# A change to a kernel

A Trainium2 kernel in Tile. Each change is traced through the code before it is run; then its result is given, and at the end why.

## The inputs

From the reference program:

~~~python
D_MODEL = 2048
BATCH = 1
SEQ = 256
DEPTH = 1
DEC_BATCH = 8
DEC_SEQ = 4
PAST_LEN = 2048
PAGE_SIZE = 128
GDN_HEADS = 8
GDN_DK = 128
GDN_DV = 128
GDN_WIDTH = GDN_HEADS * GDN_DV
CONV_WIDTH = 4
CONV_CH = GDN_HEADS * (2 * GDN_DK + GDN_DV)
RET_HEADS = 8
RET_DK = 128
RET_DV = 128
RET_QK = RET_HEADS * RET_DK
RET_WIDTH = RET_HEADS * RET_DV
MIX_WIDTH = GDN_WIDTH + RET_WIDTH
N_IN = CONV_CH + GDN_WIDTH + 2 * GDN_HEADS + 2 * RET_QK + 2 * RET_WIDTH
A_COL_START = CONV_CH + GDN_WIDTH + GDN_HEADS
DECAY_PROJ_SCALE = 0.1
D_FF = 5632
MACARON_WEIGHT = 0.5
N_ADA = 9
CHUNK = 64
ROPE_BASE = 10000.0
NORM_EPS = 1e-6
L2_EPS = 1e-6
kernel_name = "hymba_gdn_retention_macaron_adaln_step"
_first_inputs = setup_inputs
_narrow_inputs = setup_inputs
~~~

The reference program's inputs, by name, type and shape:

~~~text
x_prompt: float32 [1, 256, 2048]
x_sample: float32 [8, 4, 2048]
state_gdn: float32 [1, 8, 8, 128, 128]
state_conv: float32 [1, 8, 3, 3072]
state_ret: float32 [1, 8, 8, 128, 128]
c_prompt: float32 [1, 2048]
c_sample: float32 [8, 2048]
w_ada: float32 [1, 2048, 18432]
b_ada: float32 [1, 18432]
norm_ffn1: float32 [1, 2048]
w1_gate: float32 [1, 2048, 5632]
w1_up: float32 [1, 2048, 5632]
w1_down: float32 [1, 5632, 2048]
norm_mix: float32 [1, 2048]
w_in: float32 [1, 2048, 8208]
conv_w: float32 [1, 4, 3072]
a_log: float32 [1, 8]
dt_bias: float32 [1, 8]
gdn_norm_w: float32 [1, 128]
ret_gn_w: float32 [1, 1024]
ret_gn_b: float32 [1, 1024]
w_out: float32 [1, 2048, 2048]
norm_ffn2: float32 [1, 2048]
w2_gate: float32 [1, 2048, 5632]
w2_up: float32 [1, 2048, 5632]
w2_down: float32 [1, 5632, 2048]
w_ada_final: float32 [2048, 4096]
b_ada_final: float32 [4096]
norm_final: float32 [2048]
~~~

## The kernel

This version passes the check below. Parts that the changes do not touch are left out, as marked.

~~~python
from contextlib import ExitStack, nullcontext
import numpy as np
import concourse.bacc as bacc
import concourse.bass as bass
import concourse.tile as tile
from concourse import bass_utils, mybir
F32 = mybir.dt.float32
F32R = mybir.dt.float32r
AF = mybir.ActivationFunctionType
ALU = mybir.AluOpType
AX = mybir.AxisListType
PSUM = bass.MemoryType.PSUM
P = 128
D = 2048
NC = D // P
SEQ = 256
NB = 8
NTS = 4
NS = NB * NTS
T = SEQ + NS
DFF = 5632
NF = DFF // P
H = 8
HG = 4
GK = 11
GQ = 16
NG = NF // GK
R3 = 3 * NS
# ... lines 29 to 33 left out
def constants():
# ... lines 35 to 51 left out
    hh = r // NS
# ... lines 53 to 55 left out
    c["bsel"] = 1.0 * ((r % NS // NTS)[:, None] == np.arange(NB)[None, :])
# ... lines 57 to 67 left out
    for g in range(2):
        lgr = lg[g * HG + hh]
        dts.append(np.where((row <= col) & blk, np.exp(rel * lgr[:, None]), 0.0) * sc)
# ... lines 71 to 76 left out
    c["rep"] = 1.0 * (row % NS == np.arange(3 * NS)[None, :] % NS)
# ... lines 78 to 85 left out
CW = _o
# ... lines 87 to 93 left out
PW = _o
PW0 = NC * 9 + 15 * NC
LG = [float(np.log1p(-(2.0 ** (-5.0 - h)))) for h in range(H)]
class Clock:
    def __init__(self, tc):
# ... lines 99 to 101 left out
        self.done, self.read, self.slots = {}, {}, {}
# ... lines 103 to 105 left out
        self.last = 0.0
    def sync(self):
        ins = self.tc.nc.cur_bb.bb.instructions
        for k in range(self.seen, len(ins)):
            self.one(ins[k])
        self.seen = len(ins)
    def slot(self, t):
        if t.name not in self.done:
            names = self.slots.setdefault(t.tag, [])
            names.append(t.name)
            self.done[t.name] = 0.0
            self.read[t.name] = self.freed(t.tag, t.tag_meta.bufs + 1)
    def freed(self, tag, bufs):
        names = self.slots.get(tag, [])
        return max(self.read[names[-bufs]], self.done[names[-bufs]]) if len(names) >= bufs else 0.0
    def one(self, i):
        aps = [x for x in list(i.outs) + list(i.ins) if hasattr(x, "bass_ap")]
        aps = [x for x in aps if getattr(x.bass_ap.tensor, "tag_meta", None) is not None]
        nout = len([x for x in i.outs if x in aps])
        dense = "Matmult" in type(i).__name__ and aps[0].bass_ap.tensor.name.startswith("acc")
        if "Matmult" in type(i).__name__ and self.tight and not dense:
            self.tc.add_manual_dep(i, self.dense.name, mybir.DependencyInfo(
                mybir.DependencyClass.NoSync, mybir.DependencyReason.DATA), reason="behind the dense matmul")
        if dense:
            self.dense = i
        for x in aps:
            self.slot(x.bass_ap.tensor)
        size = lambda x: int(np.prod([n for _, n in list(x.ap)[1:]]))
        use = [(x.bass_ap.tensor.name, size(x), k < nout) for k, x in enumerate(aps)
               if x.bass_ap.tensor.name not in self.fixed]
        if not use:
# ... lines 137 to 143 stand in the diff
            d = 0.012 + n / 2400 if aps[1].dtype == F32R else 2 * max(0.111, 0.012 + n / 1200)
            self.pe = max(self.pe, ready) + d
            end = self.pe + 0.2
        else:
            n = max(n for _, n, _ in use)
            if getattr(i, "op", None) == ALU.pow:
                d = 0.55 + 0.1 * n
            else:
                a, b = RATE.get(str(i.engine).split(".")[-1], RATE["Pool"])
                d = a + b * n
            end = self.place(self.busy.setdefault(str(i.engine), []), ready, d) + d + 0.08
            self.last = max(self.last, end)
        for n, _, out in use:
            t = self.done if out else self.read
            t[n] = max(t[n], end)
    def place(self, busy, ready, d):
        while busy and busy[0][1] < self.pe - 30:
            busy.pop(0)
        t, at = ready, len(busy)
        for k, (a, b) in enumerate(busy):
            if t + d <= a:
                at = k
# ... lines 166 to 169 left out
class Side:
    def __init__(self, clock):
        self.tasks = []
        self.slot = 0
        self.clock = clock
        self.bank = None
    def add(self, gen, *tiles):
        self.clock.sync()
        self.tasks.append([max([self.clock.done[t.tensor.name] + SLACK for t in tiles] + [0.0]), gen])
    def pump(self, force=False):
# ... lines 180 to 184 left out
            self.slot += 1
            if self.slot % EVERY:
                return
        else:
            c.pe = max(c.pe, min(t[0] for t in self.tasks))
        n = 0
        for t in list(self.tasks):
            if t[0] <= c.pe and n < MOST and (force or c.freed(self.bank, 4) <= c.pe):
                n += 1
                c.last = 0.0
                try:
                    w = next(t[1])
                    c.sync()
                    t[0] = max(c.last + SLACK, c.pe + SLOT * (w or 1))
                except StopIteration:
                    self.tasks.remove(t)
                    c.sync()
    def drain(self):
        while self.tasks:
            self.pump(True)
SLOT = 0.4
SLACK = 0.3
# ... lines 207 to 212 stand in the diff
WPV = 4
HQ = ((0, 1), (1, 2), (2, 4), (4, 8), (8, 12), (12, 16))
FAST = 2
def build(tc, a):
    nc = tc.nc
    es = ExitStack()
    pool = lambda name, bufs=1, **kw: es.enter_context(tc.tile_pool(name=name, bufs=bufs, **kw))
    cp = pool("cp")
    raw = pool("raw", 4)
    hilo = pool("hilo", 3)
    adar = pool("adar", 1)
    drp = pool("drp", 1, space=bass.MemoryType.DRAM)
    nrm = pool("nrm", 2)
    acc = pool("acc", 3, space=PSUM)
    pada = pool("pada", 1, space=PSUM)
    mp = pool("mp", 4, space=PSUM)
    V, S, G, E = nc.vector, nc.scalar, nc.gpsimd, nc.tensor
    clock = Clock(tc)
    side = Side(clock)
    prm = cp.tile([P, PW], F32, name="prm")
    nc.sync.dma_start(out=prm[:, :PW0], in_=a["prm"][:, :PW0])
    xT = cp.tile([P, NC, T], F32, name="xT")
    hH = cp.tile([P, NC, T], F32R, name="hH")
    hL = cp.tile([P, NC, T], F32R, name="hL")
    clock.fixed = {t.tensor.name for t in (prm, xT, hH, hL)}
# ... lines 238 to 247 left out
    cS = cp.tile([P, NC, 32], F32, name="cS")
    G.memset(cS, 0.0)
    cth = nrm.tile([P, NC, 9], F32, name="hx", bufs=3)
    cT = pv("cT").rearrange("p (k m) -> p k m", m=9)
    S.activation(cth, cT, AF.Tanh, scale=0.5)
    V.scalar_tensor_tensor(cS[:, :, 0:9], cth, 1.0, cT, ALU.add, ALU.mult)
    bias = pv("bias").rearrange("p (s b) -> p s b", s=11)
    gain = pv("gain").rearrange("p (s b) -> p s b", s=4)
    def bc(ap, shape):
        return ap.to_broadcast(shape)
    def b4(ap):
        return ap.rearrange("p (b t) -> p b t", t=NTS)
    res = {}
    def ada_tile(ps, k, w, n):
        for c in range(4):
            mm = E.matmul(ps[32 * c:32 * c + 32, :n], cS[:, k, :], w[:, n * c:n * c + n],
                          start=(k == 0), stop=(k == NC - 1), skip_group_check=True, tile_position=(0, 32 * c))
        return mm
    def ada_turn(ps, n):
        s = hilo.tile([P, 512], F32, name="adas", tag="wlo")
        S.activation(s[:, :n], ps[:, :n], AF.Copy, scale=0.5)
        tp = mp.tile([P, 512], F32, name="mp")
        for j in range(n // P):
            E.transpose(tp[:, P * j:P * j + P], s[:, P * j:P * j + P], ident)
        return tp[:, :n].rearrange("p (j c m) -> p j c m", c=4, m=32)
    def ada_out(out, tp, bs, g):
# ... lines 274 to 277 left out
        for j in range(nj):
            V.tensor_tensor(o[:, j], tp[:, j, :, 0:9], bc(b[:, j].unsqueeze(2), [P, nb, 9]), ALU.add)
        if g is not None:
            V.scalar_tensor_tensor(out, out, 1.0, bc(g.unsqueeze(2), [P, g.shape[1], 9]), ALU.add, ALU.mult)
    class Seg:
        def __init__(self, seg, kind, gi=0):
            self.seg, self.kind, self.gi = seg, kind, gi
        def step(self, k, w):
            if k == 0:
                self.ps = pada.tile([P, 512], F32, name="pada")
            ada_tile(self.ps, k, w, 512)
            if k == NC - 1:
                t = f"ada_{self.kind[0]}"
                out = res[self.seg] = adar.tile([P, NC, 9], F32, name=t, tag=t, bufs=2)
                ada_out(out, ada_turn(self.ps, 512), bias[:, self.seg, :],
                        gain[:, self.gi, :] if self.kind == "A" else None)
                if self.kind == "GQ":
                    V.tensor_scalar(out, out, 0.25, None, op0=ALU.mult)
    class Feed:
# ... lines 297 to 303 left out
        def load(self):
            s, k = divmod(self.i + len(self.ahead), NC)
            if s < len(self.q):
                w = self.pool.tile([P, D], F32, name="raw")
                nc.sync.dma_start(out=w, in_=a["wada"][SEGPOS[self.q[s][0]], k])
                self.ahead.append(w)
        def tick(self, rate):
            self.debt += rate
            if len(self.ahead) < BURST:
                self.load()
            while self.debt >= BURST:
                self.debt -= BURST
                for _ in range(BURST):
                    self.one()
        def one(self):
            if self.i >= len(self.q) * NC:
                return
            s, k = divmod(self.i, NC)
            if k == 0:
                self.cur = Seg(*self.q[s])
            if not self.ahead:
                self.load()
            self.cur.step(k, self.ahead.pop(0))
            self.i += 1
        def until(self, nseg):
            while self.i < min(nseg, len(self.q)) * NC:
                self.one()
    def wsplit(r, k0, k1):
        n = (k1 - k0) * P
        hi = hilo.tile([P, 8 * P], F32R, name="whi")
        lo = hilo.tile([P, 8 * P], F32R, name="wlo")
        src = r[:, k0 * P:k1 * P]
        for c in range(0, n, WPA * P):
            b = slice(c, min(n, c + WPA * P))
            S.activation(hi[:, b], src[:, b], AF.Copy)
        for c in range(0, n, WPV * P):
# ... lines 340 to 349 stand in the diff
        return x[k] if isinstance(x, list) else x[:, k]
    def start(key):
        name, i, nk = key
        r = raw.tile([P, NC * P], F32, name="raw")
        src = a[name][divmod(i, NC)] if name[:2] == "wd" else a[name][i]
        nc.sync.dma_start(out=r[:, :nk * P], in_=src)
        return r, wsplit(r, 0, 8)
    def block_steps(key, xh, xl, pauses=()):
        nk = key[2]
        ps = acc.tile([P, 512], F32, name="acc")
        r, part = pre.pop(key) if key in pre else start(key)
        parts = {0: part}
        if not pauses:
            with held():
                parts[8] = wsplit(r, 8, nk)
        for k in range(nk):
            if k in pauses:
                yield
            if k == 8 and pauses:
                parts[8] = wsplit(r, 8, nk)
            if k == (AHEAD if nk == NC else 0) and key in NEXT:
                with held():
                    pre[NEXT[key]] = start(NEXT[key])
# ... lines 373 to 379 stand in the diff
            try:
                next(gen)
            except StopIteration as e:
                return e.value
    def block(name, i, nk=NC, xh=hH, xl=hL):
        return finish(block_steps((name, i, nk), xh, xl))
    hold = []
    def held():
        return tc.issue_after(hold[0]) if hold else nullcontext()
    def split(hi, lo, x):
        S.activation(hi, x, AF.Copy)
        V.tensor_tensor(lo, x, hi.bitcast(F32), ALU.subtract)
    TOK = ((0, 128, 0, 0), (128, 128, 0, 128), (160, 32, 96, 256))
    class Norm:
        def __init__(self):
            self.ss = nrm.tile([P, T], F32, name="ss", bufs=1)
            self.pre = []
            self.later = []
        def sums(self, src, first, last):
            if first:
                self.ps = mp.tile([P, 512], F32, name="mp")
            for t, (c, n, w, o) in enumerate(TOK):
                self.mm = E.matmul(self.ps[:, t:t + 1], src[:, c:c + P], ones1, start=(first and t == 0),
                                   stop=last, skip_group_check=True)
        def add(self, j):
            sq = self.ss if j == 0 else nrm.tile([P, T], F32, name="hx", bufs=3)
            act = S.activation(sq, xT[:, j], AF.Square)
            if j == NC - 1:
                hold.append(act.ins)
# ... lines 409 to 412 left out
        def rows(self):
# ... lines 414 to 416 left out
            rb = mp.tile([P, 512], F32, name="mp")
            G.tensor_tensor(r, s2, mhalf[:, :3], ALU.pow)
            for t, (c, n, w, o) in enumerate(TOK):
                self.mm = E.matmul(rb[:, o:o + n], r[:, t:t + 1].to_broadcast([P, P]), ident[:, w:w + n],
                                   start=True, stop=True, skip_group_check=True)
            for f in self.later:
                f()
            return rb
    def row_samples(rb):
        rs = nrm.tile([P, NS], F32, name="rBs", bufs=1)
        V.tensor_copy(rs, rb[:, SEQ:T])
        return rs
    def spread(ap, k0, k1):
        return bc(ap[:, k0:k1, 1:9].unsqueeze(3), [P, k1 - k0, NB, NTS])
    def q4(ap):
        return ap.rearrange("p k (b t) -> p k b t", t=NTS)
    def sample_pre(k0, k1, A):
        t = nrm.tile([P, 4, NS], F32, name="hs", bufs=4)[:, :k1 - k0]
        G.tensor_tensor(q4(t), q4(xT[:, k0:k1, SEQ:]), spread(A, k0, k1), ALU.mult)
        return t
    def sample_post(t, rs, k0, k1, B, eng=None, out=None):
        eng = eng or G
        eng.tensor_tensor(t, t, bc(rs.unsqueeze(1), [P, k1 - k0, NS]), ALU.mult)
        eng.tensor_tensor(q4(t if out is None else out), q4(t), spread(B, k0, k1), ALU.add)
    def h_chunks(rb, rs, k0, k1, A, B, pre=None):
        first = k0 == 0
        def scaled(j):
            t = nrm.tile([P, T], F32, name="hx", bufs=3)[:, :SEQ]
            V.scalar_tensor_tensor(t, xT[:, j, :SEQ], A[:, j, 0:1], rb[:, :SEQ], ALU.mult, ALU.mult)
            S.activation(hH[:, j, :SEQ], t, AF.Identity, bias=B[:, j, 0:1])
# ... lines 447 to 467 stand in the diff
            feed.one()
        rb, rs = nm.rows(), None
# ... lines 470 to 475 stand in the diff
    def residual(ps, j, g, x0=None):
        x0 = xT[:, j] if x0 is None else x0
        V.scalar_tensor_tensor(xT[:, j, :SEQ], ps[:, :SEQ], g[:, j, 0:1], x0[:, :SEQ], ALU.mult, ALU.add)
        t = nrm.tile([P, NB, NTS], F32, name="rs")
        V.tensor_tensor(t, b4(ps[:, SEQ:T]), bc(g[:, j, 1:9].unsqueeze(2), [P, NB, NTS]), ALU.mult)
        V.tensor_tensor(b4(xT[:, j, SEQ:]), b4(x0[:, SEQ:]), t, ALU.add)
    class Ffn:
        def __init__(self, wd, gseg, feed, es):
            self.fp = es.enter_context(tc.tile_pool(name="ffn", bufs=2))
            feed.pool = es.enter_context(tc.tile_pool(name="adaw", bufs=BURST))
            self.wd, self.gseg, self.feed = wd, gseg, feed
        def slot(self, name, dt=F32R):
            return self.fp.tile([P, T], dt, name=name, tag=name[:2], bufs=GK + LEAD)
        def act(self, pg, pu, aH, aL):
            th = self.fp.tile([P, T], F32, name="th")
            S.activation(th, pg[:, :T], AF.Tanh, scale=0.5)
            t1 = self.fp.tile([P, T], F32, name="t1")
            V.scalar_tensor_tensor(t1, th, 1.0, pg[:, :T], ALU.add, ALU.mult)
            V.tensor_tensor(t1, t1, pu[:, :T], ALU.mult)
            aH.append(self.slot("aH"))
            aL.append(self.slot("aL"))
            split(aH[-1], aL[-1], t1)
        def gate_up(self, n, i0, rate, i1, aH, aL):
            for i in range(len(aH), i1):
                pg = block(f"wg{n}", i0 + i)
                self.feed.tick(rate)
# ... lines 502 to 508 stand in the diff
                ps = block(self.wd, g * NC + j, GK, aH, aL)
                self.feed.tick(rate)
# ... lines 511 to 516 stand in the diff
                    put = lambda j=j: nc.gpsimd.dma_start(out=xd[:, j], in_=xT[:, j])
                    if j < NC - 1:
                        put()
                    else:
                        nm.later.append(put)
    def groups(f, acts, n, off, rates, after, aseg, nseg, late=None, second=None):
        for g in range(1, NG):
            nxt = second if g == 1 and second else ([], [])
            f.gate_up(n, g * GK - off, rates[0], LEAD, *nxt)
            if g == 1:
                f.feed.until(1)
                if late:
                    late()
            f.down(g - 1, *acts, rates[1])
# ... lines 531 to 537 stand in the diff
    feed = Feed([(2, "GQ"), (4, "A", 1), (3, "B"), (5, "G"), (7, "A", 2), (6, "B")])
    ff = Ffn("wd1", 2, feed, fs)
    A1 = adar.tile([P, NC, 9], F32, name="ada_A", tag="ada_A", bufs=2)
    B1 = adar.tile([P, NC, 9], F32, name="ada_B", tag="ada_B", bufs=2)
    class Piece:
        def __init__(self, n):
            self.k0, self.k1 = PIECES[n]
            self.n, self.i, self.w = n, 0, self.k1 - self.k0
            self.per = 8 // self.w
        def one(self):
            if self.i >= NC // self.per:
                return False
            if self.i == 0:
                self.ps = pada.tile([P, 512], F32, name="pada")
            w = feed.pool.tile([P, D], F32, name="raw")
            nc.sync.dma_start(out=w, in_=a["wadaq"][PIECE0[self.n] + self.i])
            c = D // self.per
            for i in range(self.per):
                self.mm = ada_tile(self.ps, self.per * self.i + i, w[:, c * i:c * i + c], c // 4)
            self.i += 1
            return True
        def finish(self):
            while self.one():
                pass
            b = slice(self.k0, self.k1)
            tp = ada_turn(self.ps, D // self.per // 4)
            ada_out(A1[:, b], tp[:, :, 0:2], bias[:, 1, b], gain[:, 0, b])
            ada_out(B1[:, b], tp[:, :, 2:4], bias[:, 0, b], None)
    pieces = [Piece(n) for n in range(len(PIECES))]
    pieces[0].one()
    for q in range(4):
        nc.sync.dma_start(out=xT[:, 4 * q:4 * q + 4],
                          in_=a["xT"][:, 4 * q * T:4 * (q + 1) * T].rearrange("p (k t) -> p k t", t=T))
    nc.scalar.dma_start(out=ident, in_=a["cst"][:, :P])
    nm = Norm()
    odd = ff.fp.tile([P, T], F32, name="th")
    for j in range(NC):
        ss = odd if j % 2 else nm.ss
        sq = ss if j < 2 else nrm.tile([P, T], F32, name="hx", bufs=3)
        S.activation(sq, xT[:, j], AF.Square)
        if j >= 2:
            V.tensor_tensor(ss, ss, sq, ALU.add)
    V.tensor_tensor(nm.ss, nm.ss, odd, ALU.add)
    nm.sums(nm.ss, True, True)
    while pieces[0].one():
        pass
    with tc.issue_after(pieces[0].mm.ins):
        rb = nm.rows()
    rs = row_samples(rb)
    rB = ff.fp.tile([P, T], F32, name="rB", bufs=1)
    part = [[ff.slot(n, F32) for _ in range(GQ)] for n in ("aHq", "aLq")]
    off = 0
    acts = [([], []), ([], [])]
    for n, (k0, k1) in enumerate(PIECES):
        nk = k1 - k0
        pieces[n].finish()
        h_chunks(rB if n else rb, rs, k0, k1, A1, B1)
        if n == 0:
            V.tensor_copy(rB, rb[:, :T])
        last = n == len(PIECES) - 1
        per = 4 // nk
        for i0 in range(0, GQ, per):
            r = raw.tile([P, D], F32, name="raw")
            c = 2 * nk * P
            src = a["w1q"][off + i0 * P * c:off + (i0 + per) * P * c].rearrange("(i p c) -> p i c", p=P, c=c)
            nc.sync.dma_start(out=r[:, :per * c].rearrange("p (i c) -> p i c", c=c), in_=src)
            hi, lo = wsplit(r, 0, 8)
            for i in range(i0, i0 + per):
                for w in range(2):
                    ps = acc.tile([P, 512], F32, name="acc")
                    for k in range(nk):
                        o = (2 * nk * (i - i0) + nk * w + k) * P
                        three(ps, hi[:, o:o + P], lo[:, o:o + P], hH[:, k0 + k], hL[:, k0 + k], k == 0, k == nk - 1)
                    dst = part[w][i]
                    if n == 0:
                        S.activation(dst, ps[:, :T], AF.Copy)
                    else:
                        V.tensor_tensor(dst, ps[:, :T], dst, ALU.add)
                if last:
                    ff.act(part[0][i], part[1][i], *acts[i // GK])
            if not last:
                nxt = pieces[n + 1]
                while nxt.i * GQ < (i0 + per) * (NC // nxt.per):
                    nxt.one()
            else:
                feed.tick(0.7 * per)
        off += GQ * P * 2 * nk * P
    def late():
        G.tensor_copy(prm[:, PW0:PW0 + 1], res[2][:, 0, 0:1])
        nc.gpsimd.dma_start(out=prm[:, PW0:], in_=a["prm"][:, PW0:])
# ... lines 628 to 638 stand in the diff
    ff.gate_up(2, 0, 0.35, GK, *first)
# ... lines 640 to 659 stand in the diff
    V, S, G, E = nc.vector, nc.scalar, nc.gpsimd, nc.tensor
    pv, bc, mp, acc, xT, hH, hL = (L[k] for k in ("pv", "bc", "mp", "acc", "xT", "hH", "hL"))
    ident, ones1, mhalf, res = (L[k] for k in ("ident", "ones1", "mhalf", "res"))
    block, split, residual, side, b4 = (L[k] for k in ("block", "split", "residual", "side", "b4"))
    clock = L["clock"]
    es = ExitStack()
    c1 = es.enter_context(tc.tile_pool(name="mc", bufs=1))
    w2 = es.enter_context(tc.tile_pool(name="mw", bufs=2))
    w1 = es.enter_context(tc.tile_pool(name="mw1", bufs=1))
    clock.sync()
    clock.tight = True
    cst = c1.tile([P, CW - P], F32, name="cst")
    nc.gpsimd.dma_start(out=cst, in_=a["cst"][:, P:])
    def cc(name):
        o, n = COFF[name]
        return cst[:, o - P:o - P + n]
    ones = ones1.to_broadcast([P, P])
    hist = pv("hist").rearrange("p (k b) -> p k b", k=24)
    cw = pv("conv_w").rearrange("p (k j) -> p k j", k=24)
    xd, gd = L["xd"], L["gd"]
    mix = xT
    sm = c1
# ... lines 682 to 686 left out
    def mm(out, lhsT, rhs, start=True, stop=True):
        E.matmul(out, lhsT, rhs, start=start, stop=stop, skip_group_check=True)
    def bank():
        t = mp.tile([P, 512], F32, name="mp")
# ... lines 691 to 694 left out
    def bc2(ap, n):
        return bc(ap.unsqueeze(1), [P, 2, n])
    wb = pv("wba")
    wb2 = L["hilo"].tile([P, NC, 32], F32R, name="whi")
    split(wb2[:, :, 0:16], wb2[:, :, 16:32], wb.rearrange("p (k m) -> p k m", m=16))
    pba = acc.tile([P, 512], F32, name="acc")
    for k in range(NC):
        E.matmul(pba[:32, :T], wb2[:, k], hH[:, k], start=(k == 0), stop=False)
        E.matmul(pba[:32, :T], wb2[:, k], hL[:, k], start=False, stop=(k == NC - 1))
# ... lines 704 to 707 left out
    def decay_task():
        ba = w2.tile([32, T], F32, name="xp")
        V.tensor_copy(ba, pba[:32, :T])
        bas = w1.tile([32, HG, NS], F32, name="d0")
        V.tensor_copy(bas, bc(ba[:, SEQ:].unsqueeze(1), [32, HG, NS]))
# ... lines 713 to 722 left out
        V.tensor_tensor(sel, pt[:, 32:48].rearrange("p (a h) -> p a h", h=HG),
                        bc(cc("oneh").unsqueeze(1), [P, 4, HG]), ALU.mult)
# ... lines 725 to 728 left out
        S.activation(th, ab[:, 0], AF.Tanh, scale=0.5)
        beta = t18("beta")
        V.tensor_scalar(beta, th, 0.5, 0.5, op0=ALU.mult, op1=ALU.add)
        betah = t18("betah")
        V.tensor_scalar(betah, beta, 0.5, None, op0=ALU.mult)
# ... lines 734 to 739 left out
        S.activation(ee, ny, AF.Exp)
        ww = t18("b_w")
        V.tensor_scalar(ww, ee, 1.0, None, op0=ALU.add)
        dd = t18("b_d")
        V.tensor_scalar(dd, ww, -1.0, None, op0=ALU.add)
        V.tensor_tensor(dd, ee, dd, ALU.subtract)
        al = t18("b_al")
        S.activation(al, pv("alog"), AF.Exp)
        ln = t18("b_ln")
        S.activation(ln, ww, AF.Ln)
        V.tensor_tensor(ln, ln, dd, ALU.add)
        V.tensor_scalar(y, y, 0.0, None, op0=ALU.max)
# ... lines 752 to 767 left out
        E.transpose(pg[:18, P:2 * P], gc, ident)
        gr = w2.tile([18, P], F32, name="dtr")
        S.activation(gr, pg[:18, P:2 * P], AF.Copy)
# ... lines 771 to 774 left out
        S.activation(egc, gc, AF.Exp)
        V.tensor_scalar(t18("negc"), egc, -1.0, None, op0=ALU.mult)
        kdec = t18("kdec")
        V.tensor_tensor(kdec, gcl[:, 18:36], gc, ALU.subtract)
        S.activation(kdec, kdec, AF.Exp)
        egl = sm.tile([P, 82], F32, name="egl")
        S.activation(egl, gcl[:, 18:100], AF.Exp)
        k2 = sm.tile([P, 2, HG], F32, name="kdec2")
        V.tensor_tensor(k2, bc(kdec[:, 16:18].unsqueeze(2), [P, 2, HG]), bc(cc("oneh").unsqueeze(1), [P, 2, HG]),
# ... lines 784 to 791 left out
    def inverse(Lm, Tn, Tt, nch, top, late=None):
        p0 = bank()
        for c in range(nch):
            E.transpose(p0[:, P * c:P * c + P], Tn[:, c], ident)
        S.activation(Tt.rearrange("p c n -> p (c n)"), p0[:, :nch * P], AF.Copy)
        yield
        m = 2
        while True:
# ... lines 800 to 803 left out
            if m > 2:
                for c in range(nch):
                    E.transpose(p1[:, P * (2 + c):P * (3 + c)], Tt[:, c], ident)
                Tn = w2.tile([P, 2, P], F32, name="Tn")
                S.activation(Tn[:, :nch].rearrange("p c n -> p (c n)"), p1[:, 2 * P:(2 + nch) * P], AF.Copy)
            z = w2.tile([P, 2, 64], F32, name="z")
            V.tensor_tensor(z[:, :nch], p1[:, :64 * nch].rearrange("p (c n) -> p c n", c=nch),
                            bc(cc(f"z{m}").unsqueeze(1), [P, nch, 64]), ALU.mult)
            yield
            if late and m == 16:
                yield from late()
# ... lines 815 to 818 left out
            V.tensor_tensor(t, t, p2[:, :64 * nch].rearrange("p (c n m) -> p c n m", c=nch, m=m), ALU.subtract)
# ... lines 820 to 823 left out
    def decay_rows(cols):
        r = w2.tile([P, 2, P], F32, name="z")[:, :len(cols)]
        nc.gpsimd.dma_start(out=r, in_=gd[cols.start:cols.stop:cols.step].unsqueeze(0).to_broadcast([P, len(cols), P]))
        return r
    def decays(prv, cols, mD, mT):
        n = len(cols)
        d0 = w1.tile([P, 2, P], F32, name="d0")
        V.tensor_tensor(d0[:, :n], prv, bc(mD.unsqueeze(1), [P, n, P]), ALU.add)
        d1 = w2.tile([P, 2, P], F32, name="d1")
        V.tensor_tensor(d1[:, :n], prv, bc(mT.unsqueeze(1), [P, n, P]), ALU.add)
        for c, col in enumerate(cols):
            S.activation(d0[:, c], d0[:, c], AF.Exp, bias=sc["gc"][:, col:col + 1], scale=-1.0)
            S.activation(d1[:, c], d1[:, c], AF.Exp, bias=sc["ngc"][:, col:col + 1])
        return d0, d1
    def token_sums(ps, n, t):
        e = w2.tile([P, 4], F32, name="rq")
        for i in range(2 * n):
            S.activation(t, ps[i], AF.Square, accum_out=e[:, i:i + 1])
# ... lines 842 to 855 left out
    def gdn_norm(o, eq):
        on = w2.tile([P, P], F32, name="on", bufs=3)
        ss = w2.tile([P, 1], F32, name="oss")
        S.activation(on, o, AF.Square, accum_out=ss)
# ... lines 860 to 862 left out
        V.tensor_scalar(on, o, r, None, op0=ALU.mult)
        return on
    def ret_norm(o):
# ... lines 866 to 873 left out
        on = w2.tile([P, P], F32, name="on", bufs=3)
        V.tensor_scalar(on, o, mv[:, 0:1], r, op0=ALU.subtract, op1=ALU.mult)
        return on
    grp = {}
    def group(kind, g):
        key = (kind, g)
        if key not in grp:
# ... lines 881 to 884 left out
            grp[key] = t
        return grp[key]
    def conv(ps, bi, dst, sdst, cvo):
# ... lines 888 to 891 left out
        S.activation(xp[:, 3:3 + SEQ], ps[:, :SEQ], AF.Copy)
        S.activation(xs[:, :, 3:7], b4(ps[:, SEQ:T]), AF.Copy)
# ... lines 894 to 900 left out
        S.activation(t, y, AF.Tanh, scale=0.5)
# ... lines 902 to 908 left out
    def gate(ps, dst, sdst):
        t = w1.tile([P, T], F32, name="ct")
        S.activation(t, ps[:, :T], AF.Tanh, scale=0.5)
# ... lines 912 to 915 left out
    def gdn_head(h):
        g, hh = divmod(h, HG)
        gt = group("G", g)
        cs = slice(NS * hh, NS * hh + NS)
        f = {}
        cvo = w2.tile([P, 3, 27], F32, name="cvo")
        for n, i in (("k", 1), ("q", 0), ("v", 2)):
            t = w2.tile([P, SEQ], F32, name="f" + n)
            ps = block("win", 8 * i + h)
# ... lines 925 to 932 left out
        ps = block("win", 24 + h)
# ... lines 934 to 936 left out
    def gdn_task(h, f):
# ... lines 938 to 942 left out
        for c in range(2):
            E.transpose(pt[:, P * c:P * c + P], f["q"][:, ch[c]], ident)
            E.transpose(pt[:, P * (2 + c):P * (3 + c)], f["k"][:, ch[c]], ident)
# ... lines 946 to 948 left out
        for c in range(2):
            S.activation(kd[:, c], pt[:, P * (2 + c):P * (3 + c)], AF.Copy, scale=sc["kdec"][:, cols[c]:cols[c] + 1])
        bv = []
        def values():
# ... lines 953 to 955 left out
            bv.append(w2.tile([P, 2, P], F32, name="bv"))
            for c in range(2):
                E.transpose(pt[:, P * c:P * c + P], f["v"][:, ch[c]], ident)
# ... lines 959 to 987 left out
        S.activation(vn, pv0[:, :P], AF.Copy)
# ... lines 989 to 1009 left out
        E.transpose(p1[:, P:2 * P], on0, ident)
        S.activation(vn, p1[:, :P], AF.Copy)
# ... lines 1012 to 1022 left out
        E.transpose(p3[:, :P], on1, ident)
        V.scalar_tensor_tensor(mix[:, h, ch[1]], p3[:, :P], gnw, f["z"][:, ch[1]], ALU.mult, ALU.mult)
    order = [("sg", "gs", 0), ("sr", "rs", 0), ("sg", "gs", 1), ("sr", "rs", 1)]
    states = {}
    def load_state(n, hh):
        src, _, g = order[n]
        s = w2.tile([P, NB, P], F32, name="st8", bufs=4)
# ... lines 1030 to 1036 left out
    def state_products(n, gt, sk, kinds):
# ... lines 1038 to 1040 left out
        for w in kinds:
            for q in range(2):
                ps = bank()
                for hh in range(HG):
                    r = slice(NS * hh, NS * hh + NS)
                    E.matmul(ps[r], gt["kq"][:, w, r], states[n, hh][:, 4 * q:4 * q + 4].rearrange("p b e -> p (b e)"),
                             start=True, stop=True, tile_position=(0, NS * hh))
# ... lines 1048 to 1054 left out
    def thrice(ap):
        r = []
        for hh in range(0, HG, 2):
            t = w2.tile([P, 2, 3, NS], F32, name="Tn")
            for i in range(2):
                c = NS * (hh + i)
                V.tensor_copy(t[:, i], bc(ap[:, c:c + NS].unsqueeze(1), [P, 3, NS]))
                r.append(t[:, i].rearrange("p r n -> p (r n)"))
        return r
    def key_parts(kS, scale):
# ... lines 1065 to 1067 left out
        for hh in range(HG):
            E.transpose(pk[:R3, P * hh:P * hh + P], ks[hh], ident)
        k3 = w1.tile([R3, HG, P], F32R, name="skq")
        pkv = grp4(pk[:R3])
        V.tensor_tensor(k3, pkv, bc(scale.unsqueeze(2), [R3, HG, P]), ALU.mult)
        lo = slice(NS, 2 * NS)
        for hh in range(HG):
            V.scalar_tensor_tensor(k3[lo, hh], pkv[lo, hh], scale[lo, hh:hh + 1], k3[lo, hh].bitcast(F32),
                                   ALU.mult, ALU.subtract)
        return k3
    def value_parts(pv_):
        v3 = w1.tile([R3, HG, P], F32R, name="v3")
        S.activation(v3, grp4(pv_[:R3]), AF.Copy)
        lo = slice(2 * NS, R3)
        V.tensor_tensor(v3[lo], grp4(pv_[lo]), v3[lo].bitcast(F32), ALU.subtract)
        return v3
    def state_update(k3, v3, sts, glf, n):
        _, dst, g = order[n]
        for q in range(2):
            m = bc(cc("bsel")[:R3, 4 * q:4 * q + 4].unsqueeze(2), [R3, 4, P])
            for hh in range(HG):
                vb = w1.tile([R3, 4, P], F32R, name="vb")
                V.tensor_tensor(vb, bc(v3[:, hh].bitcast(F32).unsqueeze(1), [R3, 4, P]), m, ALU.mult)
# ... lines 1091 to 1103 left out
    def gdn_group(g):
# ... lines 1105 to 1114 left out
        E.transpose(pk[:, :P], qS, ident)
        E.transpose(pk[:, P:2 * P], kS, ident)
        E.transpose(pk[:, 2 * P:3 * P], vS, ident)
# ... lines 1118 to 1141 left out
        S.activation(vn, pn[:, :P], AF.Copy)
# ... lines 1143 to 1151 left out
        on = gdn_norm(qs, eq[:, 0:1])
# ... lines 1153 to 1156 left out
        E.transpose(p3[:, :P], on, ident)
# ... lines 1158 to 1175 left out
    def ret_head(h):
        g, hh = divmod(h, HG)
        gt = group("R", g)
        cs = slice(NS * hh, NS * hh + NS)
        f = {}
        for n, i, w in (("k", 1, 0), ("q", 0, 1)):
            f[n] = w1.tile([P, SEQ], F32, name="r" + n)
            ps = block("win", 32 + 8 * i + h)
            rotary(ps, f[n], gt["kq"][:, w, cs])
        f["v"] = w1.tile([P, SEQ], F32, name="rv")
        ps = block("win", 48 + h)
        S.activation(f["v"], ps[:, :SEQ], AF.Copy)
        S.activation(gt["v"][:, cs], ps[:, SEQ:T], AF.Copy)
# ... lines 1189 to 1191 left out
        ps = block("win", 56 + h)
# ... lines 1193 to 1195 left out
    def ret_out(p, h, c, z):
        y = w2.tile([P, P], F32, name="on", bufs=3)
        V.tensor_scalar(y, p, rgw[:, h:h + 1], rgw[:, 8 + h:9 + h], op0=ALU.mult, op1=ALU.add)
        G.tensor_tensor(mix[:, 8 + h, c], y, z, ALU.mult)
    def ret_task(h, f):
# ... lines 1201 to 1209 left out
        for c in range(2):
            E.transpose(pt[:, P * c:P * c + P], f["k"][:, ch[c]], ident)
            E.transpose(pt[:, P * (2 + c):P * (3 + c)], f["v"][:, ch[c]], ident)
# ... lines 1213 to 1215 left out
        S.activation(vt, two(pt[:, 2 * P:]), AF.Copy)
# ... lines 1217 to 1223 left out
        S.activation(St, pS[:, :P], AF.Copy)
# ... lines 1225 to 1239 left out
        E.transpose(p2[:, :P], on0, ident)
# ... lines 1241 to 1243 left out
        E.transpose(p3[:, :P], on1, ident)
        ret_out(p3[:, :P], h, ch[1], f["z"][:, ch[1]])
    done = set()
    dtr4 = cc("dtr4").rearrange("p (g n) -> p g n", g=2)
    def ret_group(g):
# ... lines 1249 to 1256 left out
        E.transpose(pk[:, P:2 * P], vS, ident)
# ... lines 1258 to 1260 left out
        S.activation(vt, pk[:, P:2 * P], AF.Copy)
# ... lines 1262 to 1266 left out
        on = ret_norm(o)
# ... lines 1268 to 1270 left out
        done.add(g)
        p3 = bank()
        E.transpose(p3[:, :P], on, ident)
        y = w2.tile([P, P], F32, name="on", bufs=3)
        wv, bv = rgw[:, g * HG:g * HG + HG], rgw[:, 8 + g * HG:8 + g * HG + HG]
        V.tensor_tensor(grp3(y), grp3(p3[:, :P]), bc(wv.unsqueeze(2), [P, HG, NS]), ALU.mult)
        V.tensor_tensor(grp3(y), grp3(y), bc(bv.unsqueeze(2), [P, HG, NS]), ALU.add)
# ... lines 1278 to 1282 left out
        for hh in range(HG):
            E.transpose(pv3[:R3, P * hh:P * hh + P], vs[hh], ident)
# ... lines 1285 to 1296 left out
    nm = L["Norm"]()
    gt = res[5]
    for j in range(12):
        split(hH[:, j], hL[:, j], mix[:, j])
    first = [L["block_steps"](("wout", j, NC), hH, hL, (8, 12)) for j in range(3)]
    for _ in range(2):
        for b in first:
            next(b)
    while 1 not in done:
        side.pump(True)
    side.pump(True)
    for j in range(12, NC):
        split(hH[:, j], hL[:, j], mix[:, j])
    for j in range(NC):
        if j in LOADS[1:]:
            L["feed2"].load()
        ps = L["finish"](first[j] if j < 3 else L["block_steps"](("wout", j, NC), hH, hL))
        x0 = w2.tile([P, T], F32, name="xp")
        nc.gpsimd.dma_start(out=x0, in_=xd[:, j])
        residual(ps, j, gt, x0)
        nm.add(j)
        if j % 4 == 3 and j < NC - 1:
            nm.pre.append(L["sample_pre"](j - 3, j + 1, res[7]))
    side.drain()
    clock.tight = False
    es.close()
    return nm
ORDER = [("G", 0), ("G", 1), ("R", 0), ("G", 2), ("G", 3), ("R", 1), ("sG", 0), ("R", 2), ("sR", 0), ("G", 4),
         ("R", 3), ("G", 5), ("G", 6), ("R", 4), ("G", 7), ("sG", 1), ("R", 5), ("R", 6), ("sR", 1), ("R", 7)]
def after():
    def ffn(n, g0, off):
        gu = lambda g, i0, i1: [(f"w{w}{n}", i, NC) for i in range(max(0, g * GK - off + i0), g * GK - off + i1) for w in "gu"]
        dn = lambda g: [(f"wd{n}", g * NC + j, GK) for j in range(NC)]
        r = gu(0, 0, GK) if g0 == 0 else []
        for g in range(1, NG):
            r += gu(g, 0, LEAD) + dn(g - 1) + gu(g, LEAD, GK)
        return r + dn(NG - 1)
    first = ffn(1, 1, GQ)
    for kind, h in ORDER:
        if kind in "GR":
            first += [("win", (8 * i if kind == "G" else 32 + 8 * i) + h, NC) for i in (1, 0, 2, 3)]
# ... lines 1338 to 1343 stand in the diff
PIECE0 = [0, 4, 8, 16, 24]
SEGPOS = {2: 0, 4: 1, 3: 2, 5: 3, 7: 4, 6: 5, 8: 6, 10: 7, 9: 8}
def dims():
    ins = [("prm", (P, PW)), ("cst", (P, CW)), ("dtr", (H, P, P)), ("xT", (P, NC * T)), ("wada", (9, NC, P, D)), ("wadaq", (32, P, D)), ("w1q", (GQ * 2 * NC * P * P,)),
           ("wg1", (NF - GQ, P, D)), ("wu1", (NF - GQ, P, D)), ("wd1", (NG, NC, P, GK * P)),
           ("win", (64, P, D)), ("wout", (NC, P, D)),
           ("wg2", (NF, P, D)), ("wu2", (NF, P, D)), ("wd2", (NG, NC, P, GK * P)),
           ("sg", (H, P, NB, P)), ("sr", (H, P, NB, P))]
    outs = [("yT", (P, NC * T)), ("gp", (H, P, P)), ("gs", (H, P, NB, P)), ("rp", (H, P, P)),
            ("rs", (H, P, NB, P)), ("cv", (P, 24 * 27))]
    return ins, outs
def pack(x_prompt, x_sample, state_gdn, state_conv, state_ret, c_prompt, c_sample,
         w_ada, b_ada, norm_ffn1, w1_gate, w1_up, w1_down, norm_mix, w_in, conv_w, a_log, dt_bias,
         gdn_norm_w, ret_gn_w, ret_gn_b, w_out, norm_ffn2, w2_gate, w2_up, w2_down,
         w_ada_final, b_ada_final, norm_final):
    n = lambda v: np.asarray(v)
    ca = lambda v: np.ascontiguousarray(v)
    x = np.concatenate([n(x_prompt).reshape(SEQ, D), n(x_sample).reshape(NS, D)], 0)
    xT = x.T.reshape(NC, P, T).transpose(1, 0, 2).reshape(P, NC * T)
    c9 = np.concatenate([n(c_prompt), n(c_sample)], 0)
    cT = c9.T.reshape(NC, P, 9).transpose(1, 0, 2).reshape(P, NC * 9)
    ch = lambda v: n(v).reshape(-1, P).T
    wi = n(w_in)[0]
# ... lines 1367 to 1371 left out
    down = lambda w: w.reshape(NG, GK, P, NC, P).transpose(0, 3, 2, 1, 4).reshape(NG, NC, P, GK * P)
    hr = np.repeat(np.arange(HG), NS)
# ... lines 1374 to 1393 left out
    for k0, k1 in PIECES:
        c = (k1 - k0) * P
        v = np.stack([wa[:, :, 1, k0 * P:k1 * P], wa[:, :, 0, k0 * P:k1 * P]], 2)
        per = D // (2 * c)
        wq.append(v.reshape(NC // per, per, P, 2 * c).transpose(0, 2, 1, 3).reshape(NC // per, P, D))
        w1q.append(gu[:, :, :, k0:k1].reshape(-1))
    st = lambda s: n(s)[0].transpose(1, 2, 0, 3)
    return {
        "prm": ca(np.concatenate([prm[k] for k, _ in PRM], 1)),
        "cst": ca(np.concatenate([CONST[k] for k in CONST], 1)),
        "dtr": DTR, "xT": ca(xT), "wada": ca(wada), "wadaq": ca(np.concatenate(wq, 0)), "w1q": ca(np.concatenate(w1q)),
        "wg1": ca(g1[GQ:]), "wu1": ca(u1[GQ:]), "wd1": ca(down(n(w1_down)[0])),
        "win": ca(colt(blocks)), "wout": ca(colt(n(w_out)[0])),
        "wg2": ca(colt(n(w2_gate)[0])), "wu2": ca(colt(n(w2_up)[0])), "wd2": ca(down(n(w2_down)[0])),
        "sg": ca(st(state_gdn)), "sr": ca(st(state_ret)),
    }
def unpack(r):
    y = r["yT"].reshape(P, NC, T).transpose(2, 1, 0).reshape(T, D)
    cv = r["cv"].reshape(P, 24, 9, 3).transpose(2, 3, 1, 0).reshape(9, 3, 24 * P)
    ca = np.ascontiguousarray
    return (ca(y[:SEQ][None]), ca(y[SEQ:].reshape(NB, NTS, D)),
            r["gp"].reshape(1, 1, H, P, P), ca(cv[:1][None]), r["rp"].reshape(1, 1, H, P, P),
            ca(r["gs"].transpose(2, 0, 1, 3)[None]), ca(cv[1:][None]), ca(r["rs"].transpose(2, 0, 1, 3)[None]))
def kernel(**inputs):
    nc = bacc.Bacc("TRN2", target_bir_lowering=False, num_devices=1)
    ins, outs = dims()
    aps = {k: nc.dram_tensor(k, s, F32, kind="ExternalInput").ap() for k, s in ins}
# ... lines 1421 to 1425 left out
    res = bass_utils.run_bass_kernel_spmd(nc, [pack(**inputs)], core_ids=[0])
    r = {k: np.asarray(res.results[0][k]) for k, _ in outs}
    return unpack(r)
~~~

## The check

Each version is built for the chip and then run in the instruction-level simulator with its race detector on. The run must end, and the outputs must be finite and agree with the reference within bounds. A version can fail by a data race, a semaphore race, a deadlock, NaN or inf, wrong values, a read of memory that it has not written, or a refusal by the build. The simulator fills memory that was never written with NaN and refuses most reads of bytes that still belong to an earlier tile. Tile gives a tile its slot at its first write; tiles of one tag take their slots in the order in which the code first writes them, while other ready work may be reordered; a deadlock over slots is found when the kernel is built.

## Change 1, to the kernel above

~~~diff
--- before.py
+++ after.py
@@ -137,7 +137,7 @@
             return
         ready = max([self.done[n] for n, _, _ in use] + [self.read[n] for n, _, out in use if out])
         if "DMA" in type(i).__name__:
-            end = max(ready, self.pe) + 2.5
+            end = ready + 5.0 if str(i.engine).endswith("SP") else max(ready, self.pe) + 2.5
         elif "Matmult" in type(i).__name__:
             ready = max([self.done[n] for n, _, out in use if not out] + [self.read[n] for n, _, out in use if out])
             n = size(aps[0])
@@ -207,6 +207,7 @@
 RATE = {"DVE": (0.15, 1.07e-3), "Activation": (0.2, 0.75e-3), "Pool": (0.15, 2.5e-3)}
 EVERY = 2
 MOST = 3
+KEEP = 3
 BURST = 3
 LEAD = 9
 WPA = 8
@@ -340,10 +341,13 @@
             b = slice(c, min(n, c + WPV * P))
             V.tensor_tensor(lo[:, b], src[:, b], hi[:, b].bitcast(F32), ALU.subtract)
         return hi, lo
-    def three(ps, h_, l_, xh, xl, first, last):
+    def three(ps, h_, l_, xh, xl, first, last, late=False):
         E.matmul(ps[:, :T], h_, xh, start=first, stop=False)
-        E.matmul(ps[:, :T], h_, xl, start=False, stop=False)
-        E.matmul(ps[:, :T], l_, xh, start=False, stop=last)
+        if not late:
+            E.matmul(ps[:, :T], h_, xl, start=False, stop=False)
+        E.matmul(ps[:, :T], l_, xh, start=False, stop=last and not late)
+        if late:
+            E.matmul(ps[:, :T], h_, xl, start=False, stop=last)
         side.pump()
     pre = {}
     def chunk(x, k):
@@ -373,7 +377,7 @@
                 hold.clear()
             hi, lo = parts[k // 8 * 8]
             o = k % 8 * P
-            three(ps, hi[:, o:o + P], lo[:, o:o + P], chunk(xh, k), chunk(xl, k), k == 0, k == nk - 1)
+            three(ps, hi[:, o:o + P], lo[:, o:o + P], chunk(xh, k), chunk(xl, k), k == 0, k == nk - 1, key in FIRST)
         return ps
     def finish(gen):
         while True:
@@ -447,21 +451,32 @@
             return t
         def low(j, t):
             V.scalar_tensor_tensor(hL[:, j, :SEQ], t, B[:, j, 0:1], hH[:, j, :SEQ].bitcast(F32), ALU.add, ALU.subtract)
-        if rs is None:
-            rs = row_samples(rb)
+        t = sample_pre(k0, k1, A) if pre is None else pre
+        hi = hH[:, k0:k1, SEQ:]
         if first:
             t0 = scaled(0)
-        t = sample_pre(k0, k1, A) if pre is None else pre
+            V.tensor_tensor(t, t, bc(rb[:, SEQ:T].unsqueeze(1), [P, k1 - k0, NS]), ALU.mult)
+            V.tensor_tensor(q4(t), q4(t), spread(B, k0, k1), ALU.add)
+            done = V.tensor_copy(hi, t)
+            behind.append(done.ins)
+            with tc.issue_after(done.ins):
+                low(0, t0)
+                rs = row_samples(rb)
         eng = V if k1 <= FAST else G
-        sample_post(t, rs, k0, k1, B, eng)
-        hi = hH[:, k0:k1, SEQ:]
-        eng.tensor_copy(hi, t)
-        if first:
-            low(0, t0)
-        eng.tensor_tensor(hL[:, k0:k1, SEQ:], t, hi.bitcast(F32), ALU.subtract)
-        for j in range(max(k0, 1), k1):
-            low(j, scaled(j))
+        with tc.issue_after(behind[-1]):
+            if not first:
+                sample_post(t, rs, k0, k1, B, eng)
+                eng.tensor_copy(hi, t)
+            eng.tensor_tensor(hL[:, k0:k1, SEQ:], t, hi.bitcast(F32), ALU.subtract)
+            for j in range(max(k0, 1), k1):
+                low(j, scaled(j))
         return rs
+    behind = []
+    def keep_clock(n):
+        idle = mp.tile([P, 512], F32, name="mp")
+        x = cS.rearrange("p k m -> p (k m)")
+        for _ in range(n):
+            E.matmul(idle[:, :T], x[:, :P], x[:, :T], start=True, stop=True, skip_group_check=True)
     def norm_to_h(nm, A, B, feed, more):
         feed.one()
         with tc.issue_after(nm.mm.ins):
@@ -470,6 +485,7 @@
         with tc.issue_after(nm.mm.ins):
             for _ in range(more):
                 feed.one()
+            keep_clock(KEEP)
         for k0, k1 in HQ:
             q = k0 // 4
             rs = h_chunks(rb, rs, k0, k1, A, B, nm.pre[q][:, k0 - 4 * q:k1 - 4 * q] if q < 3 else None)
@@ -502,7 +518,7 @@
                 pu = block(f"wu{n}", i0 + i)
                 self.feed.tick(rate)
                 self.act(pg, pu, aH, aL)
-        def down(self, g, aH, aL, rate, nm=None, nxt=None, aseg=None, spill=False):
+        def down(self, g, aH, aL, rate, nm=None, nxt=None, aseg=None, spill=False, final=False):
             for j in range(NC):
                 if nxt and j in LOADS:
                     nxt.load()
@@ -511,6 +527,9 @@
                 residual(ps, j, res[self.gseg])
                 if nm:
                     nm.add(j)
+                    if final and j < NC - 1:
+                        x = xT[:, j, :SEQ]
+                        S.activation(x, x, AF.Copy, scale=res[aseg][:, j, 0:1])
                     if j % 4 == 3 and j < NC - 1:
                         nm.pre.append(sample_pre(j - 3, j + 1, res[aseg]))
                 if nxt and spill:
@@ -531,7 +550,7 @@
             f.gate_up(n, g * GK - off, rates[0], GK, *nxt)
             acts = nxt
         nm = Norm()
-        f.down(NG - 1, *acts, rates[1], nm, after, aseg, off > 0)
+        f.down(NG - 1, *acts, rates[1], nm, after, aseg, off > 0, off == 0)
         f.feed.until(nseg)
         return nm
     fs = ExitStack()
@@ -628,11 +647,11 @@
     feed2 = Feed([(8, "GQ"), (10, "A", 3), (9, "B")])
     feed2.pool = feed.pool
     nm = groups(ff, acts[0], 1, GQ, (0.87, 0.6), feed2, 4, 6, late, acts[1])
-    norm_to_h(nm, res[4], res[3], feed2, 3)
+    norm_to_h(nm, res[4], res[3], feed2, 1)
     fs.close()
     feed2.pool = raw
     nm = mixer(tc, a, locals())
-    norm_to_h(nm, res[7], res[6], feed2, 1)
+    norm_to_h(nm, res[7], res[6], feed2, 0)
     fs = ExitStack()
     ff = Ffn("wd2", 8, feed2, fs)
     first = [], []
@@ -640,20 +659,28 @@
     nm = groups(ff, first, 2, 0, (0.35, 0.32), None, 10, 3)
     fs.close()
     A, B = res[10], res[9]
+    with tc.issue_after(nm.mm.ins):
+        keep_clock(2)
     rb = nm.rows()
     rs = row_samples(rb)
-    with tc.tile_pool(name="fin", bufs=4) as fin:
+    with tc.tile_pool(name="fin", bufs=1) as fin:
+        y = fin.tile([P, NC, T], F32, name="y")
+        for k0, k1 in ((0, 2), (2, 4), (4, 8), (8, 12), (12, 15)):
+            V.tensor_tensor(y[:, k0:k1, :SEQ], xT[:, k0:k1, :SEQ], bc(rb[:, :SEQ].unsqueeze(1), [P, k1 - k0, SEQ]),
+                            ALU.mult)
+        V.scalar_tensor_tensor(y[:, 15, :SEQ], xT[:, 15, :SEQ], A[:, 15, 0:1], rb[:, :SEQ], ALU.mult, ALU.mult)
         for q in range(4):
-            y = fin.tile([P, 4, T], F32, name="y")
             t = nm.pre[q] if q < 3 else sample_pre(12, 16, A)
-            sample_post(t, rs, 4 * q, 4 * q + 4, B, out=y[:, :, SEQ:])
-            for j in range(4 * q, 4 * q + 4):
-                o = y[:, j - 4 * q, :SEQ]
-                V.scalar_tensor_tensor(o, xT[:, j, :SEQ], A[:, j, 0:1], rb[:, :SEQ], ALU.mult, ALU.mult)
+            sample_post(t, rs, 4 * q, 4 * q + 4, B, out=y[:, 4 * q:4 * q + 4, SEQ:])
+        for j in range(NC):
+            o = y[:, j, :SEQ]
+            if j in LAST:
+                V.tensor_scalar(o, o, B[:, j, 0:1], None, op0=ALU.add)
+            else:
                 S.activation(o, o, AF.Identity, bias=B[:, j, 0:1])
-                if j % 2:
-                    nc.sync.dma_start(out=a["yT"][:, (j - 1) * T:(j + 1) * T].rearrange("p (k t) -> p k t", t=T),
-                                      in_=y[:, j % 4 - 1:j % 4 + 1])
+            if j % 2:
+                nc.sync.dma_start(out=a["yT"][:, (j - 1) * T:(j + 1) * T].rearrange("p (k t) -> p k t", t=T),
+                                  in_=y[:, j - 1:j + 1])
     es.close()
 def mixer(tc, a, L):
     nc = tc.nc
@@ -1338,6 +1365,8 @@
     last = [("wout", j, NC) for j in range(2, NC)] + ffn(2, 0, 0)
     return {k: n for r in (first, last) for k, n in zip(r, r[1:])}
 NEXT = after()
+FIRST = {("win", 8, NC), ("wg2", 0, NC)}
+LAST = (11, 13, 15)
 LOADS = (13, 14, 15)
 AHEAD = 4
 PIECES = [(0, 2), (2, 4), (4, 8), (8, 12), (12, 16)]
~~~

### Trace

1. Hunks in order.
- `Clock.one`: changes the modelled end of SP DMAs. It is trace-time data that feeds `Side.pump`.
- `KEEP = 3`: a constant.
- `three(..., late)`: changes the order of three matmuls into one `acc` bank.
- `block_steps`: passes `key in FIRST`.
- `h_chunks`: for k0 == 0 it reads `rb` (PSUM, tag `mp`) directly, makes `rs` (tag `rBs`, bufs=1), and appends to `behind`. `keep_clock` takes one `mp` tile.
- `norm_to_h`: adds `keep_clock(KEEP)`.
- `down`: gains `final`, an in-place scale of `xT[:, j, :SEQ]`. `groups` passes `off == 0`.
- Calls to `norm_to_h`: `more` goes 3 to 1 and 1 to 0.
- Tail: `keep_clock(2)`, one `y` tile [P,16,288], batched multiplies.
- `FIRST` and `LAST` are module constants.

2. Clock. `end = ready + 5.0` is plain arithmetic, and it only moves the points at which side generators are advanced. Each generator keeps its own order, and Tile derives waits from the accesses. A changed interleaving could still alter slot order in the mixer. `pump` checks `c.freed(self.bank, 4)` unless forced, and the mixer generators are partly left out. This stays a small residual risk.

3. `three` with late. At k=0 the `h_·xh` matmul has `start=True`, then `l_·xh` has `stop=False`, then `h_·xl` has `stop=last`, which is False. At k=15 the last of the three carries stop. Only the first matmul of the bank has start. The Trainium skill's PSUM page says a matmul without `first_mm` adds where the bit is set, so reordering leaves the sum of three products per k intact. The keys ("win",8,16) and ("wg2",0,16) match block names. This closes.

4. `h_chunks` in `norm_to_h`. At (0,1), `t = nm.pre[0][:, 0:1]`, shape [P,1,32]. The multiply has one PSUM input, `rb[:, SEQ:T]`, and one SBUF input, so the one-PSUM-input rule on VectorE holds. B is added, the copy rounds into `hH` F32R, and `low(0, t0)` reads `hH[:, 0, :SEQ]`, which `scaled(0)` wrote. `rs` is returned and assigned by `rs = h_chunks(...)`, so chunk (1,2) reads the new tile. `behind` is bound in `build` before any call runs. `issue_after` adds edges only on the DVE, toward an earlier instruction, so these edges by themselves close no cycle.

5. `h_chunks` in the piece loop. Here `rs = row_samples(rb)` is already called before the loop, and the loop discards the return value: `h_chunks(rB if n else rb, rs, k0, k1, A1, B1)`. Tile R1 is written before the loop and R2 at n=0 inside `h_chunks`; both use `rBs`, bufs=1. Pieces 1 to 4 call `sample_post` with R1. Does R2's first write overwrite R1? A release depends on all accessors of R1, so R2 waits until the `sample_post` of piece 4.

6. Does that wait close a cycle? R2 has no reader. `done` precedes R2 and does not depend on it. Pieces 1 to 4 need R1, `rB`, A1, B1 and `behind[-1]`, none of which is R2. The R2 copy also reads `rb`, so `rb` keeps its `mp` bank until piece 4. Further `mp` tiles are one `tp` per piece, five in all, with four slots. With `rb` pinned, three slots remain. The sums tile frees after `rows`, and each `tp` frees after its `ada_out`. Slots come from a free pool, so tp0, tp1, tp2, tp3 and tp4 pass through the other three. Under strict rotation tp3 would want `rb`'s bank and would lock, but allocation is from free slots and other ready DVE work may overtake the R2 copy. R2 is a useless late copy of correct bytes. The suspicion closes on that allocation rule, with some doubt left.

7. `keep_clock`. `cS` is [P,16,32] F32, 512 elements per row. It is memset and filled before use and lives in `cp`. `x[:, :128]` and `x[:, :288]` are in range. The output is 288 fp32 = 1152 B in one bank, and start and stop are both True. The bank is its own tile, never read. `mp` live count in `norm_to_h`: sums, `rb`, idle, which is at most three of four. `clock.tight` is False at all these points. This closes.

8. Feed counts. `norm_to_h` calls `feed.one()` once before the first `with` and once inside it, then `more` times. Before norm 1, `down` loads at j = 13, 14, 15, giving three tiles ahead from `adaw`. Uses are 2+1 = 3, so `ahead` is empty when `fs.close()` ends that pool. No tile outlives it. In the mixer `LOADS[1:]` loads two from `raw`, and norm 2 uses 2+0 = 2, again empty.

9. Is `res[10]` ready at j=0 of the last down? Steps from the norms: 3+2 = 5. The ffn2 gate/up ticks before it number 4·22 = 88, times 0.35 = 30.8. The downs give 48·0.32 = 15.36. Together 46.16, in bursts of 3, gives 45 steps. 5+45 exceeds 48, so segments 8, 10 and 9 are all complete. `res[10]` exists in the dictionary and was written.

10. In-place scale. `nm.add(j)` squares `xT[:, j]` before the write, so the norm sums unscaled x. Tile orders the write behind that read. Only `:SEQ` is scaled, and `sample_pre` reads `SEQ:`. j=15 is skipped because of `j < NC - 1`. ACT Copy with a [P,1] scale takes the SBUF pointer operand described in the Trainium skill's ScalarE page. For ffn1, `off == 0` is False, so x is untouched there.

11. Tail. The ranges (0,2),(2,4),(4,8),(8,12),(12,15) cover 0 to 14: x·A·rb. Row 15 is multiplied by A explicitly. All 16 rows then add B, on DVE for 11, 13 and 15 and on ACT otherwise. The sample columns are written by `sample_post` for q = 0 to 3 before the stores that read pairs `j-1:j+1`. q=3 takes a fourth `hs` tile of four. Space: 16·288·4 = 18432 B against 4·4608 = 18432 B before, equal. Each multiply has one PSUM input.

12. Weighing. No certain fault was found. The riskiest access is the second `rBs` tile written while the first is still to be read. It closes because R2 has no dependants, its write waits for R1's release, and `mp` has three other banks. If it failed, it would be a slot deadlock at build. The changed side-task interleaving is the second, smaller risk. The forecast is a pass.

Verdict before the run: it passes the check (chance of passing: 70 in 100).

### Result

The version deadlocked.

~~~text
DeadlockException: Deadlock detected!
Tile rBs_294 (needed by I-295, InstTensorCopy from kernel.py::431) is waiting for a slot of tag 'rBs' (without tag= or offset=, a tile's tag is its name) of pool 'nrm' (bufs=1); all of that tag's slots are held by rBs_243.
Tile acc_333 (needed by I-334, InstMatmult from kernel.py::345) is waiting for a slot of tag 'acc' (without tag= or offset=, a tile's tag is its name) of pool 'acc' (bufs=3); all of that tag's slots are held by acc_309, acc_317, acc_325.
Tile whi_458 (needed by I-460, InstActivation from kernel.py::339) is waiting for a slot of tag 'whi' (without tag= or offset=, a tile's tag is its name) of pool 'hilo' (bufs=3); all of that tag's slots are held by whi_304, whi_362, whi_401.
Tile raw_648 (needed by I-649, InstDMACopy from kernel.py::622) is waiting for a slot of tag 'raw' (without tag= or offset=, a tile's tag is its name) of pool 'raw' (bufs=4); all of that tag's slots are held by raw_456, raw_495, raw_552, raw_591.
Tile pada_747 (needed by I-750, InstMatmult from kernel.py::264) is waiting for a slot of tag 'pada' (without tag= or offset=, a tile's tag is its name) of pool 'pada' (bufs=1); all of that tag's slots are held by pada_341.
Tile raw_895 (needed by I-896, InstDMACopy from kernel.py::572) is waiting for a slot of tag 'raw' (without tag= or offset=, a tile's tag is its name) of pool 'adaw' (bufs=3); all of that tag's slots are held by raw_748, raw_797, raw_846.
If the tiles on a line above must be live at the same time, raise bufs= for their tag or give some of them another tag.
  line 1451, in kernel: with tile.TileContext(nc) as tc:
~~~

## Trying a fix

Step 5 found this fault: rBs_294 is its R2, rBs_243 its R1, and bufs=1 leaves no second slot. The other waits listed are likely its consequences. The repair restores the dropped `rs is None` guard, so the piece loop keeps R1 and `norm_to_h` still gets its tile.

~~~diff
--- before.py
+++ after.py
@@ -462,5 +462,6 @@
             with tc.issue_after(done.ins):
                 low(0, t0)
-                rs = row_samples(rb)
+                if rs is None:
+                    rs = row_samples(rb)
         eng = V if k1 <= FAST else G
         with tc.issue_after(behind[-1]):
~~~

With the guard, piece 0 makes no second rBs tile, and pieces 1 to 4 read rBs_243 as before. Each `norm_to_h` passes None and creates one tile after the earlier one's last reader is traced. The patch adds no tile and no bytes. The risk left is a second fault that the early stop hid, mainly the changed side-task interleaving in the mixer or the extra `mp` banks of `keep_clock`. A pass is likely. Chance of passing: 82 in 100.

The patched version passed the check.

The check met no second fault behind the slot wait; the patched version was not run on a chip. The guard cures the fault, adds no order and keeps the rest of the change. It gives up nothing that is used: the copy that it drops from the piece loop has no reader. The `rs` copy that the pieces read still comes before piece 0, as in the failing version, so only `norm_to_h` places it behind `done`. No further place needs mending.

## Why change 1 failed

The rule that decides the case comes from the check's description: a tile gets its slot at its first write, and tiles of one tag are first written in code order. With `bufs=1`, a first write placed before the old tile's last read has to wait for it. The printed lines do not show which link ties those later reads to the blocked copy; likely it holds back VectorE work behind it. Before the change, `if rs is None:` kept the piece loop to one `rBs` tile.

On a chip. The build stops while the instructions are being ordered, so no program exists and nothing reaches a chip.

The trace in hindsight. Steps 5 and 6 reached the place, and step 6 closed it wrongly. Step 5 correctly found that the second tile waits for "the `sample_post` of piece 4". Step 6 then held that "R2 has no reader" makes this harmless, assuming that "other ready DVE work may overtake the R2 copy". Having no reader does not free a writer from needing a slot. That other ready work may be reordered is no promise that all work behind a writer without a slot will pass it.

The printed code showed the warning: `bufs=1`, a discarded return from `h_chunks`, later calls passing the old `rs`, and a removed `if rs is None:`.

Step 6 looked for the cycle in `mp`, a tag the message never lists. Step 12 repeated the closure, though it rightly ranked this access the riskiest and named a slot deadlock at build as the way it would fail. The side-task interleaving it ranked second is untouched in the patched version, which met no fault there.

To carry over. When a helper that allocates a `bufs=1` tile starts to run unconditionally, check every caller for an earlier tile of that tag still read afterwards. A second first write before the old tile's last read is a deadlock suspect even if nobody reads the new tile. With more slots the same question arises once the tiles still to be read hold all of them.
